# A change to a kernel

A Trainium2 kernel in Tile for eight cores. Each change is traced through the code before it is run; then its result is given, and at the end why.

## The inputs

From the reference program:

~~~python
D_MODEL = 2048
BATCH = 1
SEQ = 256
DEPTH = 1
RET_QK_DIM = 128
RET_V_DIM = 256
RET_HEADS = D_MODEL // RET_V_DIM
RET_QK_WIDTH = RET_HEADS * RET_QK_DIM
RET_WIDTH = RET_HEADS * RET_V_DIM
CHUNK = 128
DIFF_HEAD_DIM = 128
DIFF_V_DIM = 2 * DIFF_HEAD_DIM
DIFF_HEADS = D_MODEL // DIFF_V_DIM
DIFF_QK_WIDTH = DIFF_HEADS * 2 * DIFF_HEAD_DIM
DIFF_WIDTH = DIFF_HEADS * DIFF_V_DIM
Q_BLOCK = 128
ROPE_THETA = 10000.0
NORM_EPS = 1e-6
SUBLN_EPS = 1e-5
SPLIT_SIZES = (RET_QK_WIDTH, RET_QK_WIDTH, RET_WIDTH, RET_WIDTH,
               DIFF_QK_WIDTH, DIFF_QK_WIDTH, DIFF_WIDTH, DIFF_WIDTH,
               D_MODEL, D_MODEL)
SPLIT_POINTS = tuple(int(v) for v in np.cumsum(SPLIT_SIZES)[:-1])
IN_WIDTH = int(sum(SPLIT_SIZES))
kernel_name = 'hybrid_retention_diffattn_gated_block'
_drawn_inputs = setup_float32
def setup_float32(seed: int = 0) -> dict:
    key = jax.random.key(0)
    ks = jax.random.split(key, 12)
    f32 = jnp.float32
    x = jax.random.normal(ks[0], (BATCH, SEQ, D_MODEL), f32)
    norm_w = 1.0 + 0.02 * jax.random.normal(ks[1], (DEPTH, D_MODEL), f32)
    w_in = jax.random.normal(ks[2], (DEPTH, D_MODEL, IN_WIDTH), f32) * D_MODEL ** -0.5
    w_ret_up = jax.random.normal(ks[3], (DEPTH, RET_WIDTH, D_MODEL), f32) * RET_WIDTH ** -0.5
    w_diff_up = jax.random.normal(ks[4], (DEPTH, DIFF_WIDTH, D_MODEL), f32) * DIFF_WIDTH ** -0.5
    w_out = jax.random.normal(ks[5], (DEPTH, D_MODEL, D_MODEL), f32) * D_MODEL ** -0.5
    lambda_q1 = 0.1 * jax.random.normal(ks[6], (DEPTH, DIFF_HEAD_DIM), f32)
    lambda_k1 = 0.1 * jax.random.normal(ks[7], (DEPTH, DIFF_HEAD_DIM), f32)
    lambda_q2 = 0.1 * jax.random.normal(ks[8], (DEPTH, DIFF_HEAD_DIM), f32)
    lambda_k2 = 0.1 * jax.random.normal(ks[9], (DEPTH, DIFF_HEAD_DIM), f32)
    subln_w = 1.0 + 0.02 * jax.random.normal(ks[10], (DEPTH, DIFF_V_DIM), f32)
    final_norm_w = 1.0 + 0.02 * jax.random.normal(ks[11], (D_MODEL,), f32)
    return {'x': x, 'norm_w': norm_w, 'w_in': w_in, 'w_ret_up': w_ret_up,
            'w_diff_up': w_diff_up, 'w_out': w_out, 'lambda_q1': lambda_q1,
            'lambda_k1': lambda_k1, 'lambda_q2': lambda_q2, 'lambda_k2': lambda_k2,
            'subln_w': subln_w, 'final_norm_w': final_norm_w}
def setup_float32(seed=0):
    import zlib
    import numpy as np
    out = dict(_drawn_inputs(seed))
    spreads = {}
    factors = {'norm_w': 3.48,
     'lambda_q1': 30.988,
     'lambda_q2': 4.15,
     'lambda_k2': 5.648,
     'subln_w': 22.432,
     'final_norm_w': 8.457,
     'lambda_k1': 2.671}
    for name, (base, spread) in spreads.items():
        noise = np.random.default_rng([zlib.crc32(name.encode()), seed]).standard_normal(out[name].shape)
        drawn = base * np.exp(spread * noise) if base else spread * noise
        out[name] = jnp.asarray(drawn.astype(out[name].dtype))
    for name, factor in factors.items():
        out[name] = (out[name] * factor).astype(out[name].dtype)
    return out
def setup_inputs():
    return {k: jnp.asarray(v).astype(jnp.bfloat16) for k, v in setup_float32(0).items()}
~~~

## The kernel

This version passes the check below.

~~~python
import contextlib
import math
import numpy as np
import concourse.bass as bass
import concourse.tile as tile
from concourse import masks, mybir
from concourse.replica_groups import get_cc_xor_peer_info
F32 = mybir.dt.float32
BF16 = mybir.dt.bfloat16
F16 = mybir.dt.float16
ALU = mybir.AluOpType
ACT = mybir.ActivationFunctionType
AX = mybir.AxisListType
D = 2048
S = 256
P = 128
KT = 16
R8 = ("core_a", "core_b", "hbm")
GROUPS = [list(range(8))]
def input_shard_spec():
    return {
        "w_ret_up": (None, None, R8),
        "w_diff_up": (None, None, R8),
        "w_out": (None, None, R8),
    }
def _tables():
    pos = np.arange(S, dtype=np.float64)
    ret_f = np.exp(-math.log(10000.0) * np.linspace(0.0, 1.0, 64))
    rope_f = 10000.0 ** (-np.arange(0, 128, 2) / 128.0)
    tabs = np.zeros((64, 4, S), np.float32)
    for i, f in enumerate((ret_f, rope_f)):
        ang = (pos[:, None] * f[None, :]).T
        tabs[:, 2 * i] = np.cos(ang)
        tabs[:, 2 * i + 1] = np.sin(ang)
    dec = np.zeros((8, P, 256), np.float32)
    k = np.arange(P)[:, None]
    j = np.arange(S)[None, :]
    for h in range(8):
        lg = np.log1p(-np.exp2(-5.0 - h))
        dec[h] = np.where(j >= k, np.exp(lg * np.maximum(j - k, 0)), 0.0)
    return tabs.astype(np.float16), dec.astype(np.float16)
def kernel(tc: tile.TileContext, ins: dict, outs: list) -> None:
    nc = tc.nc
    with (
        tc.tile_pool(name="cst", bufs=1) as cst,
        tc.tile_pool(name="wts", bufs=1) as wts,
        tc.tile_pool(name="act", bufs=1) as act,
        tc.tile_pool(name="ps", bufs=8, space=bass.MemoryType.PSUM) as psp,
        tc.manual_schedule(),
        contextlib.ExitStack() as es,
    ):
        _body(tc, nc, ins, outs, cst, wts, act, psp, es)
def _body(tc, nc, ins, outs, cst, wts, act, psp, es):
    V, A, G, T, SY = nc.vector, nc.scalar, nc.gpsimd, nc.tensor, nc.sync
    tabs_np, dec_np = _tables()
    tabs_d = nc.inline_tensor(tabs_np, name="rot_tabs")
    dec_d = nc.inline_tensor(dec_np, name="decay_tab")
    x = ins["x"].rearrange("o (t p) d -> p (o t) d", p=P)
    w_in = ins["w_in"].rearrange("o (k p) n -> p (o k) n", p=P)
    out = outs[0].rearrange("o (t p) d -> p (o t) d", p=P)
    def bank(name, shape, dt=F32):
        return psp.tile(shape, dt, name=name, tag="bank")
    def f2k(name, shape):
        return act.tile(shape, F32, name=name, tag="f2k", bufs=8)
    zero = cst.tile([P, 512], BF16, name="zero")
    V.memset(zero[:], 0.0)
    ident = cst.tile([P, P], BF16, name="ident")
    masks.make_identity(nc, ident[:])
    xchunks = [(0, 2), (2, 4)]
    xs = {}
    def loadx(i, eng):
        a, b = xchunks[i]
        t = act.tile([P, 2, (b - a) * P], BF16, name=f"x{i}")
        eng.dma_start(out=t[:], in_=x[:, :, a * P:b * P])
        for k in range(a, b):
            xs[k] = (t, k - a)
    wd, wq, wv = {}, {}, {}
    def view(off, n, stride):
        w = n * 8
        j0, dj = off // w, stride // w
        return w_in.rearrange("p k (j c) -> p k j c", c=w)[:, :, j0:j0 + dj + 1:dj, :]
    def dma2(eng, t, src):
        if t.shape[1] == 1 or len(t.shape) == 3:
            eng.dma_start(out=t[:], in_=src)
        else:
            for j in range(2):
                eng.dma_start(out=t[:, :, j, :], in_=src[:, :, j, :])
    def w1_parts(ks, pid, alloc=True):
        a, b = ks
        n = b - a
        h256 = bass.ds(pid * 256, 256)
        qa, qb = {0: (0, 2), 1: (0, 0)}.get(a, ks)
        d = q = v = None
        if alloc:
            d = wts.tile([P, n, 2, 256], BF16, name=f"wd{a}")
            if qb > qa:
                q = wts.tile([P, qb - qa, 256], BF16, name=f"wq{a}")
            v = wts.tile([P, n, 2, 256], BF16, name=f"wv{a}")
            for i in range(n):
                wd[a + i] = (d, i)
                wv[a + i] = (v, i)
            for i in range(qb - qa):
                wq[qa + i] = (q, i)
        return (
            (d, view(6144, 256, 2048)[:, a:b, :, h256]),
            (q, w_in[:, qa:qb, 0:2048][:, :, bass.ds((pid % 2) * 1024 + (pid // 2) * 256, 256)] if qb > qa else None),
            (v, view(2048, 256, 8192)[:, a:b, :, h256]),
        )
    pid_a = A.partition_id()
    pid_v = V.partition_id()
    loadx(0, SY)
    loadx(1, SY)
    nw_raw = cst.tile([KT, P], BF16, name="nw_raw")
    G.dma_start(out=nw_raw[:], in_=ins["norm_w"].rearrange("o (k p) -> (o k) p", p=P))
    pid = SY.partition_id()
    p0, p1 = w1_parts((0, 1), pid_a), w1_parts((1, 2), pid_a)
    q0, q1 = w1_parts((0, 1), pid, False), w1_parts((1, 2), pid, False)
    dma2(A, *p0[0])
    dma2(A, *p1[0])
    x_pair = act.tile([P, 2, 2 * P], BF16, name="x_pair")
    A.dma_start(out=x_pair[:], in_=x[:, :, 512:1024][:, :, bass.ds((pid_a % 2) * 256, 256)])
    dma2(A, *p0[1])
    dma2(SY, p0[2][0], q0[2][1])
    dma2(SY, p1[2][0], q1[2][1])
    c2, c4, c8, c12 = (w1_parts(ks, pid) for ks in ((2, 4), (4, 8), (8, 12), (12, 16)))
    a2 = w1_parts((2, 4), pid_a, False)
    dma2(A, c2[0][0], a2[0][1])
    warm = cst.tile([P, 1], F32, name="warm")
    A.activation(warm[:], zero[:, 0:1], ACT.Exp)
    tabs = cst.tile([64, 4, S], F16, name="tabs")
    for i in (1, 2):
        dma2(SY, *c2[i])
    x_own = act.tile([P, 2, P], BF16, name="x_own")
    SY.dma_start(out=x_own[:], in_=x[:, :, D // 2:][:, :, bass.ds(pid * 128, 128)])
    dma2(SY, *c4[0])
    dma2(SY, *c4[2])
    dma2(SY, *c4[1])
    dma2(SY, *c8[0])
    dma2(SY, *c8[1])
    dma2(SY, *c8[2])
    dma2(SY, *c12[1])
    SY.dma_start(out=tabs[:, 0:2, :], in_=tabs_d[:, 0:2, :])
    dma2(SY, *c12[0])
    SY.dma_start(out=tabs[:, 2:4, :], in_=tabs_d[:, 2:4, :])
    for a in (0, 2):
        dma2(SY, c12[2][0][:, a:a + 2], c12[2][1][:, a:a + 2])
    h256 = bass.ds(pid * 256, 256)
    wz, wg = {}, {}
    xres = cst.tile([P, 2, 256], BF16, name="xres")
    fw = cst.tile([P, 256], BF16, name="fw")
    lam_raw = cst.tile([6, P], BF16, name="lam_raw")
    dec = cst.tile([P, 384], F16, name="dec")
    def load_z(a, n):
        t = wts.tile([P, n, 2, 256], BF16, name=f"wz{a}")
        for i in range(n):
            wz[a + i] = (t, i)
        return t, view(4096, 256, 8192)[:, a:a + n, :, h256]
    dma2(SY, *load_z(0, 4))
    dma2(SY, *load_z(4, 4))
    SY.dma_start(out=dec[:, 0:256], in_=dec_d[bass.ds(pid, 1), :, :].rearrange("o p n -> p (o n)"))
    wu = {}
    def load_up(nm, eng, halves=(0, 8)):
        if nm not in wu:
            wu[nm] = wts.tile([P, KT, 256], BF16, name=nm)
        src = ins[nm].rearrange("o (k p) n -> p (o k) n", p=P)
        for a in halves:
            eng.dma_start(out=wu[nm][:, a:a + 8, :], in_=src[:, a:a + 8, :])
    cmask = cst.tile([P, P], BF16, name="cmask")
    masks.make_causal_mask(nc, cmask[:], mask_val=-1e30)
    ones = cst.tile([P, P], F32, name="ones")
    G.memset(ones[:], 1.0)
    onesb = cst.tile([P, P], BF16, name="onesb")
    G.memset(onesb[:], 1.0)
    mhalf = cst.tile([P, 2], F32, name="mhalf")
    G.memset(mhalf[:], -0.5)
    epsf = cst.tile([P, 1], F32, name="epsf")
    G.memset(epsf[:], 1e-6)
    def rsqrt_cols(name, ss, inv_n, eps):
        m = cst.tile([P, 2], F32, name=name + "_m")
        G.tensor_scalar(m[:], ss[:], inv_n, eps, ALU.mult, ALU.add)
        r = cst.tile([P, 2], F32, name=name)
        G.tensor_tensor(r[:], m[:], mhalf[:], ALU.pow)
        return r
    o_ret = act.tile([P, 8, 2, S], BF16, name="o_ret")
    o_diff = act.tile([P, 8, 2, S], BF16, name="o_diff")
    ms = [[act.tile([P, 8, P], BF16, name=f"m_{hf}{cb}") for cb in range(2)] for hf in range(2)]
    h_all = [act.tile([P, 8, 128], F32, name=f"h_{i}") for i in range(2)]
    ss_all = [act.tile([P, 8, n], F32, name=f"ss_{i}") for i, n in ((0, 2), (1, 3))]
    xg = act.tile([P, 8, P + 4], F32, name="xg")
    xq = act.tile([P, 2, 2, P], F32, name="xq")
    rg = act.tile([P, S], BF16, name="rg")
    shared = [t[:] for t in (xg, xq, rg, o_ret, o_diff, *ms[0], *ms[1], *h_all, *ss_all)]
    cc = es.enter_context(tc.collective(replica_groups=GROUPS, shared_outs=shared, sems=11))
    def gather(i, dst, src, pat, wait=()):
        cc.remote_dma_broadcast_einops(dst[:], src[:], remote_sem=cc.sems[i], repeat=pat)
        if wait is not None:
            got = wait or (dst,)
            cc.wait_inc(cc.sems[i], 16 * len(got), acquire=[t[:] for t in got])
    p_dq = bank("p_dq", [P, 2, S])
    p_dk = bank("p_dk", [P, 2, S])
    p_rqk = bank("p_rqk", [P, 2, S])
    p_v = [bank(f"p_v{rt}", [P, 512]) for rt in range(2)]
    for i in range(4):
        pb = (p_dq, p_dk, p_rqk)[i % 3]
        T.matmul(pb[:].rearrange("p a s -> p (a s)"), zero[:, 0:P], zero[:], start=True, stop=i < 1)
    nwp = bank("nwp", [P, KT], BF16)
    nw = cst.tile([P, KT], F32, name="nw")
    ident2 = cst.tile([P, P], BF16, name="ident2")
    V.tensor_scalar(ident2[:], ident[:], 2.0, None, ALU.mult)
    xT = {}
    pt = {}
    ssp = cst.tile([P, 2, 2], F32, name="ssp")
    def squares(c):
        a, b = xchunks[c]
        for rt in range(2):
            junk = act.tile([P, 512], BF16, name="junk", bufs=2)
            A.activation(junk[:, 0:(b - a) * P], xs[a][0][:, rt, :], ACT.Square, accum_out=ssp[:, rt, c:c + 1])
    def transposes(c):
        a, b = xchunks[c]
        p = bank(f"xt{c}", [P, b - a, S], BF16)
        xt = xs[a][0]
        for i in range(b - a):
            for rt in range(2):
                T.transpose(p[:, i, rt * P:(rt + 1) * P], xt[:, rt, i * P:(i + 1) * P], ident[:])
        if c == 0:
            T.transpose(nwp[:], nw_raw[:], ident[:KT, :KT])
            V.tensor_copy(nw[:], nwp[:])
        for i in range(b - a):
            kt = a + i
            t = act.tile([P, S], BF16, name=f"xT{kt}")
            V.tensor_scalar(t[:], p[:, i, :], nw[:, kt:kt + 1], None, ALU.mult)
            xT[kt] = t
        squares(c)
    xo = act.tile([P, P + 4], F32, name="xo")
    par = pid_v % 2
    def swap(dst, src, si, parity):
        for arm in tc.SwitchCoreId([mybir.EngineType.Pool]):
            peer = get_cc_xor_peer_info(arm.logical, 1, node_id_4=arm.node_id_4)
            at = arm.logical % 2 if parity else slice(None)
            cc.remote_dma(dst[:, at], src[:, at], remote_sem=cc.sems[si], pid=peer.peer_pid,
                          routing_id=peer.peer_routing_id, dma_engine_mask=peer.peer_dma_mask)
        cc.wait_inc(cc.sems[si], 16, acquire=[dst[:]])
    def pair_block():
        p = bank("p_pair", [P, 2, S], BF16)
        for i in range(2):
            for rt in range(2):
                T.transpose(p[:, i, rt * P:(rt + 1) * P], x_pair[:, rt, i * P:(i + 1) * P], ident[:])
        nwq = cst.tile([P, 2], F32, name="nwq")
        V.tensor_copy(nwq[:].unsqueeze(1), nw[:, 4:8].rearrange("p (h k) -> p h k", k=2)[:, bass.ds(par, 1), :])
        for i in range(2):
            V.tensor_scalar(xq[:, bass.ds(par, 1), i, :].bitcast(BF16), p[:, i:i + 1, :], nwq[:, i:i + 1], None, ALU.mult)
        swap(xq, xq, 3, True)
        for i in range(4):
            xT[4 + i] = xq[:, i // 2, i % 2, :].bitcast(BF16)
        for rt in range(2):
            junk = act.tile([P, 512], BF16, name="junk", bufs=2)
            A.activation(junk[:, 0:256], x_pair[:, rt, :], ACT.Square, scale=0.5, accum_out=xo[:, P + 2 + rt:P + 3 + rt])
    def own_block():
        p = bank("p_own", [P, S], BF16)
        for rt in range(2):
            T.transpose(p[:, rt * P:(rt + 1) * P], x_own[:, rt, :], ident[:])
        nwo = cst.tile([P, 1], F32, name="nwo")
        V.tensor_copy(nwo[:], nw[:, 8:][:, bass.ds(pid_v, 1)])
        for rt in range(2):
            junk = act.tile([P, 512], BF16, name="junk", bufs=2)
            A.activation(junk[:, 0:P], x_own[:, rt, :], ACT.Square,
                         accum_out=xo[:, P + rt:P + rt + 1])
        V.tensor_scalar(xo[:, 0:P].bitcast(BF16), p[:, 0:S], nwo[:], None, ALU.mult)
        gather(4, xg, xo, "R p c -> S p R c")
        for i in range(8):
            xT[8 + i] = xg[:, i, 0:P].bitcast(BF16)
    def pass_qk(pb, sel, kts):
        for j in range(2):
            for kt in kts:
                if sel is None:
                    q, i = wq[kt]
                    w = q[:, i, j * P:(j + 1) * P]
                else:
                    d, i = wd[kt]
                    w = d[:, i, sel, j * P:(j + 1) * P]
                T.matmul(pb[:, j, :], w, xT[kt][:], start=False, stop=kt == KT - 1 and j == 1)
    def pass_v(kts, between=None):
        for rt in range(2):
            if rt and between:
                between()
            for kt in kts:
                v, i = wv[kt]
                T.matmul(p_v[rt][:], xT[kt][:, rt * P:(rt + 1) * P], v[:, i, :, :].rearrange("p j c -> p (j c)"),
                         start=kt == 0, stop=kt == KT - 1)
    def pass1(a, b):
        pass_qk(p_dq, 0, range(a, b))
        pass_qk(p_dk, 1, range(a, b))
        pass_qk(p_rqk, None, range(a, b))
        pass_v(range(a, b))
    transposes(0)
    transposes(1)
    pass_qk(p_dq, 0, range(0, 2))
    pass_qk(p_dk, 1, range(0, 2))
    pair_block()
    pass_qk(p_rqk, None, range(0, 2))
    pass_v(range(0, 2))
    pass_qk(p_dq, 0, range(2, 4))
    pass_qk(p_dk, 1, range(2, 4))
    pass_qk(p_rqk, None, range(2, 4))
    pass_v(range(2, 4), own_block)
    pass_qk(p_dq, 0, range(4, 8))
    pass_qk(p_dk, 1, range(4, 8))
    pass_v(range(4, 8))
    pass_qk(p_rqk, None, range(4, 8))
    pass_qk(p_dq, 0, range(8, 12))
    for i, nl in enumerate(("lambda_q1", "lambda_k1", "lambda_q2", "lambda_k2")):
        A.dma_start(out=lam_raw[i:i + 1, :], in_=ins[nl][0:1, :])
    A.dma_start(out=lam_raw[4:6, :], in_=ins["subln_w"].rearrange("o (e p) -> (o e) p", p=P))
    pass_qk(p_dk, 1, range(8, 12))
    ss = cst.tile([P, 2], F32, name="ss")
    ssl = cst.tile([P, 2], F32, name="ssl")
    V.tensor_reduce(ssl[:], ssp[:], AX.X, ALU.add)
    V.tensor_reduce(ss[:], xg[:, :, P:P + 4].rearrange("p r (k t) -> p t r k", k=2), AX.XY, ALU.add)
    V.tensor_tensor(ss[:], ss[:], ssl[:], ALU.add)
    r = rsqrt_cols("r", ss, 1.0 / D, 1e-6)
    rhi = cst.tile([P, 2], BF16, name="rhi")
    V.tensor_copy(rhi[:], r[:])
    rlo = cst.tile([P, 2], F32, name="rlo")
    V.tensor_tensor(rlo[:], r[:], rhi[:], ALU.subtract)
    dgs = act.tile([P, 2, 2, P], BF16, name="dgs")
    for i, src in enumerate((r, rlo)):
        for rt in range(2):
            V.tensor_scalar(dgs[:, i, rt, :], ident[:], src[:, rt:rt + 1], None, ALU.mult)
    hr = cst.tile([P, 2], F32, name="hr")
    V.tensor_scalar(hr[:], r[:], 0.5, None, ALU.mult)
    pass_qk(p_rqk, None, range(8, 12))
    def row_bcast():
        rb_ps = bank("rb_ps", [P, S])
        for i in range(2):
            T.matmul(rb_ps[:], onesb[:], dgs[:, i, :, :].rearrange("p t c -> p (t c)"), start=i == 0, stop=i == 1)
        A.copy(rb[:], rb_ps[:])
        for i, E in ((0, V), (2, G)):
            for q in (0, 64):
                E.tensor_tensor(tabr[q:q + 64, i:i + 2, :], tabs[:, i:i + 2, :],
                                rb[0:64].unsqueeze(1).broadcast_to([64, 2, S]), ALU.mult)
    rb = cst.tile([P, S], F32, name="rb")
    tabr = cst.tile([P, 4, S], F32, name="tabr")
    lp = bank("lp", [P, 6], BF16)
    T.transpose(lp[:], lam_raw[:], ident[:6, :6])
    lt = cst.tile([P, 6], F32, name="lt")
    V.tensor_copy(lt[:], lp[:])
    lj = cst.tile([P, 2], F32, name="lj")
    V.tensor_tensor(lj[:], lt[:, 0:4:2], lt[:, 1:4:2], ALU.mult)
    pass_v(range(8, 12), row_bcast)
    pass_qk(p_rqk, None, range(12, 16))
    ls = bank("ls", [P, 2])
    T.matmul(ls[:], ones[:], lj[:], start=True, stop=True)
    le = cst.tile([P, 2], F32, name="le")
    A.activation(le[:], ls[:], ACT.Exp)
    nlam = cst.tile([P, 1], F32, name="nlam")
    pass_qk(p_dq, 0, range(12, 16))
    pass_qk(p_dk, 1, range(12, 16))
    pass_v(range(12, 14))
    pass_v(range(14, 16))
    def rotary(name, pb, ti, swap):
        cos = tabr[:, ti:ti + 1, :].broadcast_to([P, 2, S])
        sin = tabr[:, ti + 1:ti + 2, :].broadcast_to([P, 2, S])
        t1 = f2k(name + "_t1", [P, 2, S])
        t2 = f2k(name + "_t2", [P, 2, S])
        if swap:
            sw = f2k(name + "_sw", [P, 2, S])
            A.activation(sw[0:64], pb[64:128], ACT.Copy, scale=-1.0)
            A.activation(sw[64:128], pb[0:64], ACT.Copy)
        else:
            V.scalar_tensor_tensor(t2[0:64], pb[64:128], -1.0, sin[64:128], ALU.mult, ALU.mult)
            V.tensor_tensor(t2[64:128], pb[0:64], sin[0:64], ALU.mult)
        V.tensor_tensor(t1[:], pb[:], cos, ALU.mult)
        if swap:
            V.tensor_tensor(t2[:], sw[:], sin, ALU.mult)
        return t1, t2
    def rotated(name, ts, E):
        o = act.tile([P, 2, S], BF16, name=name)
        E.tensor_tensor(o[:], ts[0][:], ts[1][:], ALU.add)
        return o
    p_z = [bank(f"p_z{rt}", [P, 512]) for rt in range(2)]
    def zproj(n0, n1):
        for n in range(n0, n1):
            ha, m = divmod(n, KT)
            rt, i8 = divmod(m, 8)
            kt = ha * 8 + i8
            w, i = wz[kt]
            T.matmul(p_z[rt][:], xT[kt][:, rt * P:(rt + 1) * P], w[:, i, :, :].rearrange("p j c -> p (j c)"),
                     start=kt == 0, stop=kt == KT - 1)
    p_g = {}
    def gproj(n0, n1):
        for n in range(n0, n1):
            b, m = divmod(n, 2 * KT)
            cb, kt = divmod(m, KT)
            if n % (2 * KT) == 0:
                p_g[b] = bank(f"p_g{b}", [P, 2, S])
            w, i = wg[kt]
            T.matmul(p_g[b][:, cb, :], w[:, i, b, cb * P:(cb + 1) * P], xT[kt][:], start=kt == 0, stop=kt == KT - 1)
    if True:
        rt1, rt2 = rotary("rqk", p_rqk, 0, False)
        rsend = act.tile([P, S], BF16, name="rsend")
        rqk = act.tile([P, 2, S], BF16, name="rqk")
        own, other = bass.ds(par, 1), bass.ds(1 - par, 1)
        V.tensor_tensor(rsend[:].unsqueeze(1), rt1[:, other, :], rt2[:, other, :], ALU.add)
        swap(rg, rsend, 5, False)
        t, src = load_z(8, 8)
        V.memset(t[:, 0, 0, 0:1], 0.0)
        V.tensor_tensor(rqk[:, own, :], rt1[:, own, :], rt2[:, own, :], ALU.add)
        dma2(SY, t, src)
        vg = view(14336, 256, 2048)[:, :, :, h256]
        gt = [wts.tile([P, 8, 2, 256], BF16, name=f"wg{a}") for a in (0, 8)]
        for b in range(2):
            for n, t in enumerate(gt):
                SY.dma_start(out=t[:, :, b, :], in_=vg[:, n * 8:n * 8 + 8, b, :])
                for i in range(8):
                    wg[n * 8 + i] = (t, i)
        load_up("w_ret_up", SY)
        load_up("w_diff_up", SY, (0,))
        dq = rotated("dq", rotary("dq", p_dq, 2, True), G)
        G.tensor_copy(dec[:, 256:384], dec[:, 0:128])
        dk = rotated("dk", rotary("dk", p_dk, 2, True), V)
        vv = []
        for rt in range(2):
            t = act.tile([P, 512], BF16, name=f"v{rt}")
            A.activation(t[:], p_v[rt][:], ACT.Copy, scale=r[:, rt:rt + 1])
            vv.append(t)
        V.tensor_copy(rqk[:, other, :], rg[:].unsqueeze(1))
        zproj(0, 7)
        V.tensor_tensor(nlam[:], le[:, 1:2], le[:, 0:1], ALU.subtract)
        V.tensor_scalar(nlam[:], nlam[:], -0.2, None, ALU.add)
        scale = 128.0 ** -0.5
        sds = []
        for qb in range(2):
            n = 128 * (qb + 1)
            sd = bank(f"s_d{qb}", [P, 2, n])
            for c in range(2):
                T.matmul(sd[:, c, :], dq[:, c, qb * P:(qb + 1) * P], dk[:, c, 0:n], start=True, stop=True)
            sds.append(sd)
        s_ret = bank("s_ret", [P, 384])
        T.matmul(s_ret[:, 0:256], rqk[:, 1, 0:128], rqk[:, 0, :], start=True, stop=True)
        T.matmul(s_ret[:, 256:384], rqk[:, 1, 128:256], rqk[:, 0, 128:256], start=True, stop=True)
        attn = act.tile([P, 384], BF16, name="attn")
        soft = []
        for qb in range(2):
            sd = sds[qb]
            n = 128 * (qb + 1)
            V.tensor_tensor(sd[:, :, n - P:n], sd[:, :, n - P:n], cmask[:].unsqueeze(1).broadcast_to([P, 2, P]), ALU.add)
            mx = cst.tile([P, 2], F32, name=f"mx{qb}")
            V.tensor_reduce(mx[:], sd[:], AX.X, ALU.max)
            nb = cst.tile([P, 2], F32, name=f"nb{qb}")
            V.tensor_scalar(nb[:], mx[:], -scale, None, ALU.mult)
            pe = act.tile([P, 2, 128 * (qb + 1)], BF16, name=f"pe{qb}")
            sm = cst.tile([P, 2], F32, name=f"sm{qb}")
            for c in range(2):
                A.activation(pe[:, c, :], sd[:, c, :], ACT.Exp, bias=nb[:, c:c + 1], scale=scale,
                             accum_out=sm[:, c:c + 1])
            soft.append((pe, sm))
        pT_ret = act.tile([P, 384], BF16, name="pT_ret")
        V.scalar_tensor_tensor(pT_ret[:], s_ret[:], scale, dec[:], ALU.mult, ALU.mult)
        zproj(7, 18)
        for qb in range(2):
            n = 128 * (qb + 1)
            pe, sm = soft[qb]
            rc = cst.tile([P, 2], F32, name=f"rc{qb}")
            V.reciprocal(rc[:], sm[:])
            rl = cst.tile([P, 1], F32, name=f"rl{qb}")
            V.tensor_tensor(rl[:], rc[:, 1:2], nlam[:], ALU.mult)
            t1 = act.tile([P, n], F32, name=f"at{qb}")
            V.tensor_scalar(t1[:], pe[:, 1, :], rl[:], None, ALU.mult)
            a0 = 128 * qb
            V.scalar_tensor_tensor(attn[:, a0:a0 + n], pe[:, 0, :], rc[:, 0:1], t1[:], ALU.mult, ALU.add)
        def head_out(nm, pT, vcol):
            o_ps = bank(nm + "_o", [P, 2, 256])
            vs = [vv[rt][:, vcol:vcol + 256] for rt in range(2)]
            T.matmul(o_ps[:, 0, :], pT[:, 0:128], vs[0], start=True, stop=True)
            T.matmul(o_ps[:, 1, :], pT[:, 128:256], vs[0], start=True, stop=False)
            T.matmul(o_ps[:, 1, :], pT[:, 256:384], vs[1], start=False, stop=True)
            return o_ps
        def head_stat(nm, o_ps, eps, gain):
            so = cst.tile([P, 2], F32, name=nm + "_so")
            for qb in range(2):
                junk = act.tile([P, 256], BF16, name="junk2", bufs=2)
                A.activation(junk[:], o_ps[:, qb, :], ACT.Square, accum_out=so[:, qb:qb + 1])
            rs = rsqrt_cols(nm + "_rs", so, 1.0 / 256, eps)
            sc = cst.tile([P, 2], F32, name=nm + "_sc")
            return sc, rs, gain
        def head_scale(sc, rs, gain):
            V.scalar_tensor_tensor(sc[:], rs[:], gain, hr[:], ALU.mult, ALU.mult)
            return sc
        def head_gate(ogs, qb, o_ps, sc, zz):
            og = act.tile([P, 256], BF16, name="og", bufs=4)
            V.scalar_tensor_tensor(og[:], o_ps[:, qb, :], sc[:, qb:qb + 1], zz[qb], ALU.mult, ALU.mult)
            ogs.append(og)
        def head_send(nm, ogs, dst, si, wt=None):
            oT_ps = bank(nm + "_oT", [P, 2, S], BF16)
            for qb in range(2):
                for eb in range(2):
                    T.transpose(oT_ps[:, eb, qb * P:(qb + 1) * P], ogs[qb][:, eb * P:(eb + 1) * P], ident[:])
            oT = act.tile([P, 2, S], BF16, name=nm + "_oTs")
            if wt is None:
                A.copy(oT[:], oT_ps[:])
            else:
                for eb in range(2):
                    A.activation(oT[:, eb, :], oT_ps[:, eb, :], ACT.Copy, scale=wt[:, eb:eb + 1])
            gather(si, dst, oT, "R p e s -> S p R e s")
        o_r = head_out("hr", pT_ret, 0)
        sc_r = head_stat("hr", o_r, 1e-6, 1.0)
        zproj(18, 24)
        at_ps = bank("at_ps", [P, 384], BF16)
        for b in range(3):
            T.transpose(at_ps[:, b * P:(b + 1) * P], attn[:, b * P:(b + 1) * P], ident[:])
        pT_diff = act.tile([P, 384], BF16, name="pT_diff")
        A.copy(pT_diff[:], at_ps[:])
        zproj(24, 27)
        o_d = head_out("hd", pT_diff, 256)
        sc_d = head_stat("hd", o_d, 1e-5, 0.8)
        zproj(27, 32)
        zr, zd, og_r, og_d = [], [], [], []
        for rt in range(2):
            th = f2k("th", [P, 512])
            A.activation(th[:], p_z[rt][:], ACT.Tanh, scale=hr[:, rt:rt + 1])
            zz = act.tile([P, 512], BF16, name=f"zz{rt}")
            V.scalar_tensor_tensor(zz[:], th[:], 1.0, p_z[rt][:], ALU.add, ALU.mult)
            zr.append(zz[:, 0:256])
            zd.append(zz[:, 256:512])
            if rt == 0:
                sc_r = head_scale(*sc_r)
            head_gate(og_r, rt, o_r, sc_r, zr)
        sc_d = head_scale(*sc_d)
        for rt in range(2):
            head_gate(og_d, rt, o_d, sc_d, zd)
        gproj(0, 21)
        head_send("hr", og_r, o_ret, 0)
        gproj(21, 27)
        head_send("hd", og_d, o_diff, 1, lt[:, 4:6])
        G.memset(wu["w_diff_up"][:, 8, 0:1], 0.0)
        load_up("w_diff_up", SY, (8,))
        SY.dma_start(out=xres[:], in_=x[:, :, h256])
        SY.dma_start(out=fw[:], in_=ins["final_norm_w"][h256].unsqueeze(0).broadcast_to([P, 256]))
        load_up("w_out", SY)
        gproj(27, 32)
        tg = []
        def gate(b):
            gr = f2k(f"gr{b}", [P, 2, S])
            V.tensor_tensor(gr[:], p_g[b][:], rb[:].unsqueeze(1).broadcast_to([P, 2, S]), ALU.mult)
            t = act.tile([P, 2, S], F32, name=f"tg{b}")
            A.activation(t[:], gr[:], ACT.Tanh, scale=0.5)
            tg.append(t)
        gate(0)
        gproj(32, 64)
        gate(1)
        A.activation(warm[:], epsf[:], ACT.Sqrt)
        u_ret = bank("u_ret", [P, 2, S])
        u_d = [[bank(f"u_d{hf}{cb}", [P, P]) for cb in range(2)] for hf in range(2)]
        def up_ret(cb, rows):
            for kt in range(KT):
                T.matmul(u_ret[:, cb, rows], wu["w_ret_up"][:, kt, cb * P:(cb + 1) * P],
                         o_ret[:, kt // 2, kt % 2, rows], start=kt == 0, stop=kt == KT - 1)
        def up_diff(hf, cb):
            rows = slice(hf * P, (hf + 1) * P)
            for kt in range(KT):
                T.matmul(u_d[hf][cb][:], wu["w_diff_up"][:, kt, cb * P:(cb + 1) * P],
                         o_diff[:, kt // 2, kt % 2, rows], start=kt == 0, stop=kt == KT - 1)
        m1 = f2k("m1", [P, 2, S])
        def mix_ret(cbs, rows):
            V.scalar_tensor_tensor(m1[:, cbs, rows], tg[0][:, cbs, rows], 1.0, u_ret[:, cbs, rows], ALU.add, ALU.mult)
        def mix(hf, cb):
            rows = slice(hf * P, (hf + 1) * P)
            m2 = act.tile([P, P], F32, name=f"m2{hf}{cb}")
            V.scalar_tensor_tensor(m2[:], tg[1][:, cb, rows], 1.0, u_d[hf][cb][:], ALU.add, ALU.mult)
            mx = act.tile([P, P], BF16, name=f"mix{hf}{cb}")
            V.tensor_tensor(mx[:], m2[:], m1[:, cb, rows], ALU.add)
            gather(2 + 8 * hf, ms[hf][cb], mx, "R p s -> S p R s", ms[hf] if cb else None)
        r0, r1, full = slice(0, P), slice(P, S), slice(0, S)
        up_ret(0, full)
        up_ret(1, r0)
        mix_ret(slice(0, 2), r0)
        for cb in range(2):
            up_diff(0, cb)
            mix(0, cb)
        up_ret(1, r1)
        mix_ret(slice(0, 2), r1)
        for cb in range(2):
            up_diff(1, cb)
            mix(1, cb)
        hps = {}
        def residual(hf, i):
            c0, n = pieces[hf][i]
            hps[hf, c0] = bank(f"hp{hf}{c0}", [P, n])
            if on_pe(hf, i):
                T.matmul(hps[hf, c0][:], ident2[:], xres[:, hf, c0:c0 + n], start=True, stop=False)
        pieces = [[(0, 128), (128, 128)], [(0, 128), (128, 64), (192, 64)]]
        hq = [cst.tile([P, len(p)], F32, name=f"hq{i}") for i, p in enumerate(pieces)]
        on_pe = lambda hf, i: hf == 1
        ssem = [6, 7]
        dsem = [8, 9]
        def out_part(hf, i, between=None):
            c0, n = pieces[hf][i]
            hp = hps[hf, c0]
            cols = slice(c0, c0 + n)
            for k in range(KT):
                kt, w = 2 * (k % 8) + k // 8, ms[hf][k // 8][:, k % 8, :]
                T.matmul(hp[:], w, wu["w_out"][:, kt, cols], start=k == 0 and not on_pe(hf, i), stop=k == KT - 1)
            hs = act.tile([P, n // 2], F32, name=f"hs{hf}{c0}")
            junk = act.tile([P, 256], BF16, name="junk3", bufs=2)
            last = i == len(pieces[hf]) - 1
            hv, half = hp, 0.5
            if not on_pe(hf, i):
                hv, half = act.tile([P, n], F32, name=f"hv{hf}{c0}"), 1.0
                V.scalar_tensor_tensor(hv[:], hp[:], 0.5, xres[:, hf, cols], ALU.mult, ALU.add)
            def square():
                A.activation(junk[:, 0:n], hv[:], ACT.Square, scale=half, accum_out=hq[hf][:, i:i + 1])
                if last:
                    send(ssem[hf], ss_all[hf][:], hq[hf][:])
            if last:
                square()
                if between:
                    between()
            V.scalar_tensor_tensor(hs[:].bitcast(BF16), hv[:], half, fw[:, cols], ALU.mult, ALU.mult)
            send(dsem[hf], h_all[hf][:, :, c0 // 2:(c0 + n) // 2], hs[:], False)
            if last:
                cc.wait_inc(cc.sems[dsem[hf]], 16 * (i + 1), acquire=[h_all[hf][:]])
            if not last:
                square()
                if between:
                    between()
        def send(si, dst, src, wait=True):
            cc.remote_dma_broadcast_einops(dst, src, remote_sem=cc.sems[si], repeat="R p c -> S p R c")
            if wait:
                cc.wait_inc(cc.sems[si], 16, acquire=[dst])
        def rms_a(nm, sums):
            fs = cst.tile([P, 1], F32, name="fs" + nm)
            V.tensor_reduce(fs[:], sums, AX.XY, ALU.add)
            fm = cst.tile([P, 1], F32, name="fm" + nm)
            A.activation(fm[:], fs[:], ACT.Sqrt, scale=1.0 / D, bias=epsf[:])
            return fs, fm
        def rms_b(nm, fm):
            fr = cst.tile([P, 1], F32, name="fr" + nm)
            V.reciprocal(fr[:], fm[:])
            return fr
        def scale_piece(hf, fr, a, b, eng):
            hv = h_all[hf][:, a:b, :].bitcast(BF16)
            dst = out[:, hf, :].rearrange("p (r c) -> p r c", c=256)[:, a:b, :]
            V.tensor_scalar(hv, hv, fr[:], None, ALU.mult)
            eng.dma_start(out=dst, in_=hv)
        st = {}
        def stat0():
            st["fm"] = rms_a("0", ss_all[0][:])[1]
        def scale0():
            st["fr"] = rms_b("0", st["fm"])
            scale_piece(0, st["fr"], 0, 3, SY)
        for hf in range(2):
            for i in range(len(pieces[hf])):
                residual(hf, i)
        out_part(0, 0)
        out_part(0, 1)
        out_part(1, 0, stat0)
        out_part(1, 1)
        out_part(1, 2, scale0)
        scale_piece(0, st["fr"], 3, 8, SY)
        fs1, fm1 = rms_a("1", ss_all[1][:])
        fr1 = rms_b("1", fm1)
        scale_piece(1, fr1, 0, 2, SY)
        scale_piece(1, fr1, 2, 4, A)
        scale_piece(1, fr1, 4, 6, SY)
        scale_piece(1, fr1, 6, 8, A)
~~~

## The check

Each version is built for the chip and then run in the instruction-level simulator with its race detector on. The run must end, and the outputs must be finite and agree with the reference within bounds. A version can fail by a data race, a semaphore race, a deadlock, NaN or inf, wrong values, a read of memory that it has not written, or a refusal by the build. The simulator fills memory that was never written with NaN and refuses most reads of bytes that still belong to an earlier tile. Tile gives a tile its slot at its first write; tiles of one tag take their slots in the order in which the code first writes them, while other ready work may be reordered; a deadlock over slots is found when the kernel is built. The race detector takes semaphore waits and drains, with what follows from them, as order. Queue order serves between TensorE's matmuls and transposes, except in the row-tile case below; on another engine it does not order a compute instruction's write after an earlier compute instruction's read, whatever the distance. It also counts as data races, when nothing orders them, two engines on one PSUM bank and 32-partition quadrant, reads included; two matmuls from different row tiles of one tiling mode into one bank and quadrant; and two Pool instructions in which different Q7 cores both read or both write the same 16 partitions, the cores being counted from each operand's start partition. A wait on an engine's compute instruction covers its earlier compute instructions. Most reads of SBUF or PSUM bytes last written under another tensor's name are refused, padding included.

## Change 1, to the kernel above

~~~diff
--- before.py
+++ after.py
@@ -185,7 +185,7 @@
     o_diff = act.tile([P, 8, 2, S], BF16, name="o_diff")
     ms = [[act.tile([P, 8, P], BF16, name=f"m_{hf}{cb}") for cb in range(2)] for hf in range(2)]
     h_all = [act.tile([P, 8, 128], F32, name=f"h_{i}") for i in range(2)]
-    ss_all = [act.tile([P, 8, n], F32, name=f"ss_{i}") for i, n in ((0, 2), (1, 3))]
+    ss_all = [act.tile([P, 8, n], F32, name=f"ss_{i}") for i, n in ((0, 3), (1, 3))]
     xg = act.tile([P, 8, P + 4], F32, name="xg")
     xq = act.tile([P, 2, 2, P], F32, name="xq")
     rg = act.tile([P, S], BF16, name="rg")
@@ -588,7 +588,7 @@
             hps[hf, c0] = bank(f"hp{hf}{c0}", [P, n])
             if on_pe(hf, i):
                 T.matmul(hps[hf, c0][:], ident2[:], xres[:, hf, c0:c0 + n], start=True, stop=False)
-        pieces = [[(0, 128), (128, 128)], [(0, 128), (128, 64), (192, 64)]]
+        pieces = [[(0, 128), (128, 64), (192, 64)], [(0, 128), (128, 64), (192, 64)]]
         hq = [cst.tile([P, len(p)], F32, name=f"hq{i}") for i, p in enumerate(pieces)]
         on_pe = lambda hf, i: hf == 1
         ssem = [6, 7]
~~~

### Trace

1. Hunk 1 alters `ss_all[0]` from [128, 8, 2] to [128, 8, 3] F32, 64 to 96 bytes per partition; it is in `shared` and is the destination for `ssem[0]`, which is `cc.sems[6]`. Hunk 2 alters `pieces[0]` from (0,128),(128,128) to (0,128),(128,64),(192,64). It touches `hq[0]` (now [P, 3]), the `hps[0, c0]` banks (tag "bank", 8 slots), `hs0*`, `hv0*`, `hv`/`hs` widths, and `last` for hf 0; also semaphore `dsem[0]`, `cc.sems[8]`.

2. Shapes of the send. `send(ssem[hf], ss_all[hf][:], hq[hf][:])` uses "R p c -> S p R c", so c of `hq[0]` must equal the last dim of `ss_all[0]`: 3 and 3. The widths agree. Growth is 32 bytes per partition, small, so no sum is needed.

3. Which calls follow the pieces? The residual loop is general: `for i in range(len(pieces[hf]))` gives i = 0, 1, 2 for both halves. The output calls are written out by hand: `out_part(0, 0)`, `out_part(0, 1)`, `out_part(1, 0, stat0)`, `out_part(1, 1)`, `out_part(1, 2, scale0)`. Neither hunk adds `out_part(0, 2)`. The question is what the missing call carried.

4. PSUM first, since `residual` runs six times. For hf 0, `on_pe` is false, so `bank(...)` only names the tile; there is no write until the matmuls of `out_part`. `hps[0, 192]` is named and never written, hence it takes no slot. For hf 1 the three `ident2` matmuls write first. Live banks are then u_ret and the four u_d tiles finishing, plus three hp1 banks: 5 + 3 = 8. hp00 and hp0128 reuse slots whose `mix` readers come earlier in code. The third tile adds no pressure, so no slot cycle arises from it.

5. Run hf 0 by hand. i = 0: c0 = 0, n = 128, `last = 0 == 2`, false. `hv00` is written by V, `hs00` [128, 64] is sent to `h_all[0][:, :, 0:64]` with +16 on sems[8], and `square()` writes `hq[0][:, 0:1]`; no stat send.
i = 1: c0 = 128, n = 64, `last = 1 == 2`, false. `hs0128` [128, 32] goes to `h_all[0][:, :, 64:96]`, another +16, and `square()` writes `hq[0][:, 1:2]`.
There is no i = 2. In the passing code i = 1 was last, and it issued the stat send and the wait.

6. What is lost therefore: `send(ssem[hf], ss_all[hf][:], hq[hf][:])` never runs for hf 0, so sems[6] gets no increment and its `cc.wait_inc(cc.sems[si], 16, acquire=[dst])` is never emitted either. Likewise `cc.wait_inc(cc.sems[dsem[hf]], 16 * (i + 1), ...)` on sems[8] is never emitted. Does any wait hang? Both the wait and its increments for sems[6] vanish together, and sems[8] has increments without a wait, so nothing waits for ever.

7. Who reads these bytes? `out_part(1, 0, stat0)` is not last (pieces[1] has 3), so after `square()` it calls `stat0`, which does `rms_a("0", ss_all[0][:])`: `V.tensor_reduce(fs[:], sums, AX.XY, ALU.add)` reads all 24 floats per partition of `ss_all[0]`. The only writer under that name, on any core, is the send of step 6, which no core issues. All eight cores run the same code, so no peer writes it remotely. No memset touches it. The read finds memory never written, filled with NaN.

8. Further places. `scale0` reads `h_all[0][:, 0:3, :]`, of which columns 96 to 127 have no writer, and columns 0 to 95 come from remote writes with no wait on sems[8] in front: an unordered access as well. The later `scale_piece(0, st["fr"], 3, 8, SY)` does the same. Both stand after `stat0` on the V queue; their scale `fr` also descends from the unwritten sums.

9. hf 1 is unaltered: i = 2 is last, three columns in `hq[1]` and `ss_all[1]`, `16 * 3` = 48 on sems[9] for three sends. That half closes.

10. Ranking: the read of `ss_all[0]` is certain on every schedule and precedes the `h_all[0]` reads in V's code order; the race on `h_all[0]` and NaN in the output come behind it. Forecast: the version fails at a read of memory never written, in `stat0`. Some chance remains that it is reported as NaN, or as the race on `h_all[0]`.

Verdict before the run: it reads memory that it has not written, or goes out of bounds (chance of passing: 2 in 100).

### Result

The version read memory that it had not written, or went out of bounds.

~~~text
concourse.bass_interp.WorkerFailure: Worker process crashed during simulation: 2 (exit code 1), 3 (exit code 1), 5 (exit code 1), 6 (exit code 1), 7 (exit code 1)
Worker 2 raised RuntimeError: Attempt to read data for sbuf tensor ss_0_212 (id: 51) accessed memory that's uninitialized
(The other workers' errors are in this exception's `raised`, and on stderr.)
~~~

## Trying a fix

Steps 3, 5, 6 and 7 found this fault: worker 2's uninitialized tensor `ss_0_212` (id 51) is `ss_all[0]`, read by `stat0`. A repair must run the third piece before `stat0`; that also supplies the tail of `h_all[0]` and the wait on `cc.sems[8]` of step 8.

~~~diff
--- before.py
+++ after.py
@@ -654,4 +654,5 @@
         out_part(0, 0)
         out_part(0, 1)
+        out_part(0, 2)
         out_part(1, 0, stat0)
         out_part(1, 1)
~~~

`out_part(0, 2)` fills column 2 of `hq[0]`, sends all three sums and announces 16 on `cc.sems[6]`. It also sends columns 96 to 127 of `h_all[0]` and announces 48 for three sends. The new risk is a third half-0 PSUM bank; the `u_ret` and `u_d` readers stand earlier in the code, so slots free without a cycle. Half 1 already uses the same three-piece form, so a hidden second fault is unlikely. Chance of passing: 92 in 100.

The patched version passed the check.

The pass confirms that the inserted `out_part(0, 2)` cures the fault; the patched version was not run on a chip. Both hunks of the change stay, no order beyond the three-piece protocol of half 1 is added, and nothing is given up. The run does not show separately that columns 96 to 127 of `h_all[0]` and the 48 on `cc.sems[8]` were needed. The printed code shows no other call to mend.

## Why change 1 failed

The rule that decides the case is the check's own: a version can fail by a read of memory that it has not written, here the `V.tensor_reduce` in `stat0`. A `cc.wait_inc` makes later accesses to its acquired buffer wait, so with the send and the announcement both gone nothing wrote `ss_all[0]` and nothing held `stat0` back. Before the change, `out_part(0, 1)` was the last piece of half 0 and supplied both the data and the wait.

A chip would be harmed (not run): the norm would use whatever those bytes hold, and the unsent columns of `h_all[0]` would be scaled and stored to the output. The code settles this.

The trace in hindsight. Steps 5 to 7 decided it, and they hold. The recount agrees: 64 to 96 bytes, sends to columns 0 to 63 and 64 to 95, six `residual` calls. The result settles the doubt in step 10 about NaN or a race coming first. The second fault, of step 8, is closed in the patched version by the same call: i = 2 sends columns 96 to 127 and announces 16 × 3 = 48 on `cc.sems[8]`, acquiring `h_all[0]` before `scale0` reads it.

To carry over. When a list of pieces grows and its last entry triggers a send or a wait, check that the hand-written calls reach the new last index, and who then writes the buffers that the trigger used to fill.
